# A change to a kernel

A Trainium2 kernel in raw Bass. Each change is traced through the code before it is run; then its result is given, and at the end why.

## The inputs

From the reference program:

~~~python
D_MODEL = 1024
BATCH = 1
SEQ = 1024
DEPTH = 2
GRID_W = 64
CTX_LEN = 256
HEAD_DIM = 64
ROPE_THETA = 10000.0
NORM_EPS = 1e-6
Q_BLOCK = 128
MIX_WIDTH = D_MODEL
A_HEADS = (MIX_WIDTH // 2) // (2 * HEAD_DIM)
A_QK = A_HEADS * 2 * HEAD_DIM
A_VDIM = 2 * HEAD_DIM
A_WIDTH = A_HEADS * A_VDIM
B_HEADS = (MIX_WIDTH // 2) // HEAD_DIM
B_WIDTH = B_HEADS * HEAD_DIM
NA_ROWS = 8
NA_COLS = 16
EVEN_IN = 2 * A_QK + A_WIDTH + 3 * B_WIDTH
C_HEADS = (MIX_WIDTH // 2) // HEAD_DIM
C_KV_HEADS = 2
C_REP = C_HEADS // C_KV_HEADS
C_Q = C_HEADS * HEAD_DIM
C_KV = C_KV_HEADS * HEAD_DIM
WINDOW = 128
D_HEADDIM = 64
D_INNER = MIX_WIDTH // 2
D_HEADS = D_INNER // D_HEADDIM
D_GROUPS = 2
D_HPG = D_HEADS // D_GROUPS
D_STATE = 128
D_CONV = 5
D_XBC = D_INNER + 2 * D_GROUPS * D_STATE
SSD_CHUNK = 128
ODD_IN = C_Q + 2 * C_KV + D_XBC + D_INNER + 2 * D_HEADS
N_EXPERTS = 16
EXPERT_FF = D_MODEL
CAPACITY_FACTOR = 2
~~~

The reference program's inputs, by name, type and shape:

~~~text
x: float32 [1, 1024, 1024]
c: float32 [1, 1024]
ctx: float32 [1, 256, 1024]
c_ctx: float32 [1024]
l0_w_mod: float32 [1024, 6144]
l0_b_mod: float32 [6144]
l0_g_pre_mix: float32 [1024]
l0_g_post_mix: float32 [1024]
l0_g_pre_ffn: float32 [1024]
l0_g_post_ffn: float32 [1024]
l0_w_in: float32 [1024, 3072]
l0_w_out: float32 [1024, 1024]
l0_lam_q1: float32 [64]
l0_lam_k1: float32 [64]
l0_lam_q2: float32 [64]
l0_lam_k2: float32 [64]
l0_subln_g: float32 [128]
l0_rpb: float32 [8, 15, 31]
l0_w_router: float32 [1024, 16]
l0_w_gate: float32 [16, 1024, 1024]
l0_w_up: float32 [16, 1024, 1024]
l0_w_down: float32 [16, 1024, 1024]
l1_w_mod: float32 [1024, 6144]
l1_b_mod: float32 [6144]
l1_g_pre_mix: float32 [1024]
l1_g_post_mix: float32 [1024]
l1_g_pre_ffn: float32 [1024]
l1_g_post_ffn: float32 [1024]
l1_w_in: float32 [1024, 2320]
l1_w_out: float32 [1024, 1024]
l1_sinks: float32 [8]
l1_conv_w: float32 [5, 1, 1024]
l1_conv_b: float32 [1024]
l1_a_log_f: float32 [8]
l1_a_log_b: float32 [8]
l1_dt_bias_f: float32 [8]
l1_dt_bias_b: float32 [8]
l1_d_skip: float32 [8]
l1_gnorm_g: float32 [512]
l1_w_router: float32 [1024, 16]
l1_w_gate: float32 [16, 1024, 1024]
l1_w_up: float32 [16, 1024, 1024]
l1_w_down: float32 [16, 1024, 1024]
~~~

## The kernel

This version passes the check below. Parts that the changes do not touch are left out, as marked.

~~~python
from contextlib import ExitStack
import math
import concourse.bass as bass
from concourse import mybir
F32 = mybir.dt.float32
I32 = mybir.dt.int32
U32 = mybir.dt.uint32
ALU = mybir.AluOpType
ACT = mybir.ActivationFunctionType
AX = mybir.AxisListType
P = 128
BANK = 512
D = 1024
KD = D // P
SEQ, CTX = 1024, 256
NTX, NTC = SEQ // P, CTX // P
NT = NTX + NTC
ROWS = SEQ + CTX
EPS = 1e-6
NEG = -1e30
E = 16
CAPX, CAPC = 2 * SEQ // E, 2 * CTX // E
HD = 64
START = 1
SCALE = HD ** -0.5
class Signals:
    MANY = 120
    def __init__(self, nc, stack):
        self.nc, self.stack, self.ready, self.spent, self.count = nc, stack, [], [], 0
# ... lines 30 to 46 left out
        self.ready, self.spent = self.ready + self.spent, sems
class Stage:
    signals = None
    def __init__(self, nc, name):
        self.nc, self.name, self.stack, self.sems = nc, name, ExitStack(), []
    def __enter__(self):
        return self
    def sb(self, name, shape, dt=F32):
        return self.stack.enter_context(self.nc.sbuf_tensor(f"{self.name}_{name}", shape, dt))
    def ps(self, name, shape, dt=F32):
        return self.stack.enter_context(self.nc.psum_tensor(f"{self.name}_{name}_ps", shape, dt))
    def sem(self, name):
        s = Stage.signals.take()
        self.sems.append(s)
        return s
# ... lines 62 to 70 left out
    def __init__(self, nc, K, name, side=None):
        self.nc, self.K, self.name, self.side, self.stack = nc, K, name, side, ExitStack()
    def __enter__(self):
        return self
    def sb(self, name, shape, dt=F32):
        return self.stack.enter_context(self.nc.sbuf_tensor(f"{self.name}_{name}", shape, dt, side=self.side))
    def sem(self, name):
        return Stage.signals.take()
# ... lines 79 to 82 left out
    def __init__(self, eng, sem):
        self.eng, self.sem, self.before, self.base, self.n = eng, sem, 0, 0, 0
# ... lines 85 to 89 left out
        self.before, self.n, self.per = self.before + self.n, 0, per
# ... lines 91 to 128 left out
        sp = nc.sync
# ... lines 130 to 141 left out
    def __init__(self, nc, st, K, rest, accs, name="mod", places=None, w_in=None):
        self.nc, self.rest, self.accs, self.gate = nc, rest, accs, K.gate
        self.steps = KD * len(rest)
        if places is None:
            w = st.sb(name + "_w", [P, self.SLOTS, THIRD])
            places = [w[:, s, :] for s in range(self.SLOTS)]
        self.places, self.slots = places, len(places)
        self.bias = st.sb(name + "_bias", [P, len(rest), BANK])
        self.rows = st.sb(name + "_rows", [P, len(rest), BANK])
        self.bias_in, self.multiplied, self.added, self.stored = (st.sem(f"{name}_{n}") for n in ("bias_in", "multiplied", "added", "stored"))
        self.w_in = [st.sem(f"{name}_w_in{s}") for s in range(self.slots)] if w_in is None else w_in
# ... lines 153 to 157 left out
    def load_bias(self, eng):
        for a, (_, b_mod, _) in enumerate(self.rest):
            for j in range(GROUPS):
                eng.dma_start(self.bias[strip(j), a, :], b_mod[j * BANK:(j + 1) * BANK].rearrange("(a n) -> a n", a=1).broadcast_to([2, BANK])).then_inc(self.bias_in, 16)
# ... lines 162 to 185 left out
    def __init__(self, nc, K, thirds):
        super().__init__(nc, K, "down_ahead")
        self.thirds = thirds
        self.wd = self.sb("wd", [P, 2, KD, BANK])
        flat = self.wd[:].rearrange("p h k n -> p (h k n)")
        self.places = [flat[:, s * THIRD:(s + 1) * THIRD] for s in range(RestOfModulation.SLOTS)]
        self.w_in = [self.sem(f"mod_w_in{s}") for s in range(len(self.places))]
# ... lines 193 to 199 left out
    def __init__(self, nc, K, proj, rope, subln_g, lam_vectors):
        super().__init__(nc, K, "attn_a_ahead", side="right")
        sb, sem = self.sb, self.sem
        self.rope, self.subln_g, self.lam_vectors = rope, subln_g, lam_vectors
        self.q, self.k, self.qr, self.kr = [sb("q", [P, NT, P])], [sb("k", [P, NT, P])], sb("qr", [P, NTX, P]), sb("kr", [P, NTX, P])
        self.cos, self.sin = sb("cos", [P, NTX, HD]), sb("sin", [P, NTX, HD])
        self.qT, self.kT = [sb("qT", [P, ROWS])], [sb("kT", [P, ROWS])]
        self.g, self.lv = sb("g", [P, P]), sb("lv", [P, 4, HD])
        self.rope_in, self.const_in, self.rope_done, self.t_done, self.t_out, self.dve_step, self.pool_step = (sem(n) for n in (
            "rope_in", "const_in", "rope_done", "t_done", "t_out", "dve_step", "pool_step"))
        self.q_in, self.k_in = ([sem(f"{n}{s}") for s in range(2)] for n in ("q_in", "k_in"))
        self.rows = proj.rearrange("(t p) n -> p t n", p=P)
# ... lines 212 to 231 left out
        which, tiles = self.PREP[at]
# ... lines 233 to 240 left out
        which, tiles = self.PREP[at]
        act.wait_ge(self.t_done, START + at + 1)
        to = (self.qT, self.kT)[which][0][:, tiles[0] * P:(tiles[-1] + 1) * P]
        self.nc.scalar.activation(to, T[at % 2][:, 0:len(tiles), :].rearrange("p a b -> p (a b)"), ACT.Copy,
                                  scale=SCALE if which == 0 else 1.0).then_inc(self.t_out, 1)
def project(nc, K, begun, following, res, mod, w_in, proj, window_bias):
    ROUNDS = w_in.shape[1] // BANK
    SLOTS, ORDER, PAIRS = FirstLoads.SLOTS, FirstLoads.ORDER, FirstLoads.HALF
# ... lines 249 to 253 left out
    with Stage(nc, "proj0") as st:
# ... lines 255 to 259 left out
        rows = st.sb("rows", [P, 3, HALF, PAIRS * P])
# ... lines 261 to 263 left out
        gate, bias, cond_rows = K.gate, ob[:, 1, 0], ob[:, 1, 1]
        tp = [[st.ps(f"tp{s}{h}", [P, 4, P]) for h in range(2)] for s in range(2)]
        X = [st.ps(f"x{s}", [P, BANK]) for s in range(2)]
        Z, W = st.ps("z", [P, BANK]), st.ps("w", [P, BANK])
        T = tp[0]
        acc, cond_turned = W, Z[:].rearrange("p (b r) -> p b r", r=P)
        bias_in, exp_done, silu_done, acc_done, cond_rows_done, cond_turned_done, cleared, vec_done = (
            st.sem(n) for n in ("bias_in", "exp_done", "silu_done", "acc_done", "cond_rows_done", "cond_turned_done", "cleared", "vec_done"))
# ... lines 272 to 276 left out
        copied = st.pool_sem(K, "copied")
# ... lines 278 to 557 left out
class Constants:
    def __init__(self, nc, stack):
# ... lines 560 to 562 left out
        self.gate = stack.enter_context(nc.sbuf_tensor("cond_gate", [P, 2, KD], F32))
# ... lines 564 to 577 left out
    pair = src[:, 0:NTX, :].rearrange("p t (n two) -> p t n two", two=2)
    to = dst[:].rearrange("p t (n two) -> p t n two", two=2)
# ... lines 580 to 585 left out
def differential_attention(nc, K, first, following, proj, layer_idx, out, rest):
    H = 4
    V0 = 2 * BANK
# ... lines 589 to 591 left out
    SLOTS = 3
# ... lines 593 to 598 left out
        first, n = (0, NT) if t < NTX else (NTX, NTC)
        return [list(range(j, min(j + 4, first + n))) for j in range(first, first + n, 4)]
    PREP = first.PREP
# ... lines 602 to 604 left out
    chunk_at, turn_at = [0], [len(PREP)]
# ... lines 606 to 608 left out
    with Stage(nc, "attn_a") as st:
        q, k, qr, kr, cos, sin, qT, kT, g, lv = (
            first.q, first.k, first.qr, first.kr, first.cos, first.sin, first.qT, first.kT, first.g, first.lv)
# ... lines 612 to 624 left out
        nmx = st.sb("nmx", [P, SLOTS, 2])
# ... lines 626 to 628 left out
        S = [[st.ps(f"s{s}{m}", [P, BANK]) for m in range(2)] for s in range(2)]
        T = [st.ps(f"t{s}", [P, 4, P]) for s in range(2)]
        O = st.ps("o", [P, BANK])
        const_in, rope_done, t_done, t_out, q_in, k_in = first.const_in, first.rope_done, first.t_done, first.t_out, first.q_in, first.k_in
        (s_done, r_done, c_done, a_done, o_done, o_out, lam_sum, lam_exp, dve_step, pool_step) = (st.sem(n) for n in (
            "s_done r_done c_done a_done o_done o_out lam_sum lam_exp dve_step pool_step").split())
        v_in = [st.sem(f"v_in{s}") for s in range(2)]
        copied = [st.sem(f"copied{m}") for m in range(2)]
# ... lines 637 to 640 left out
        rows = first.rows
        with nc.Block() as block:
            @block.sync
            def _(sp):
# ... lines 645 to 658 left out
                for h in range(2, H):
                    load_qk(h)
# ... lines 661 to 666 stand in the diff
            def _(pool):
# ... lines 668 to 675 left out
                def normalise(h, first=0, end=NT):
                    s, n = h % 2, end - first
                    part = ob[:, s, first:end]
                    pool.wait_ge(o_out, START + h * NT + end)
# ... lines 680 to 683 left out
                    pool.dma_start(out.rearrange("(t p) n -> p t n", p=P)[:, first:end, h * P:(h + 1) * P], part).then_inc(stored[s], 16)
# ... lines 685 to 690 stand in the diff
                normalise(H - 2)
# ... lines 692 to 694 left out
                for s in range(2):
                    pool.wait_ge(stored[s], 16 * (H // 2) + 32 * s)
            @block.scalar
            def _(act):
                act.wait_ge(lam_sum, START + 1)
                nc.scalar.activation(ls[:], ls[:], ACT.Exp).then_inc(lam_exp, 1)
                def prep_out(h, which, tiles, at):
# ... lines 702 to 709 stand in the diff
                    if n >= SLOTS:
                        act.wait_ge(c_done, START + n - SLOTS + 1)
                    nc.scalar.activation(e[:, s, m, 0:w], e[:, s, m, 0:w], ACT.Exp, bias=nmx[:, s, m:m + 1], scale=-1.0,
                                         accum_out=sums[:, s, m:m + 1]).then_inc(exp_done[m], 1)
# ... lines 714 to 717 left out
                def output(n):
# ... lines 719 to 724 left out
                    nc.scalar.activation(sq[:, n % 2], O[:, 0:P], ACT.Square, scale=r[:, n % 4, 0:1],
                                         accum_out=ms[:, h % 2, t:t + 1]).then_inc(o_out, 1)
# ... lines 727 to 814 left out
            def _(pe):
# ... lines 816 to 863 left out
                for n in range(ITEMS):
# ... lines 865 to 880 left out
                    for j in todo[2:]:
# ... lines 882 to 887 stand in the diff
        self.win = st.sb("win", [GRID, 2, 15 * GRID])
        self.mask = st.sb("mask", [GRID, GRID])
        self.zeroed, self.cleared, self.spread_done, self.masked, self.step = (
            st.sem(n) for n in ("zeroed", "cleared", "spread_done", "masked", "bias_step"))
        self.win_in, self.win_out = ([st.sem(f"{n}{s}") for s in range(2)] for n in ("win_in", "win_out"))
    def clear(self, pool):
        self.nc.gpsimd.memset(self.win[:], 0.0).then_inc(self.zeroed, 1)
    def spread(self, sp):
# ... lines 896 to 898 left out
        for h in range(8):
            last = 1 if h == 7 else 0
            sp.dma_start(table[:, h * 15 * LINE:(h + 1) * 15 * LINE + last], zeros[:, 0:15 * LINE + last]).then_inc(self.cleared, 16)
        sp.wait_ge(self.cleared, START + 128)
        sp.dma_start(table[:, 0:BIASES * LINE].rearrange("w (b l) -> w b l", l=LINE)[:, :, 0:31],
                     self.rpb.rearrange("h r c -> (h r) c").unsqueeze(0).broadcast_to([GRID, BIASES, 31])).then_inc(self.spread_done, 16)
        sp.wait_ge(self.spread_done, START + 16)
# ... lines 906 to 921 stand in the diff
        link(nc.gpsimd.memset(mask[:], 0.0))
        link(nc.gpsimd.affine_select(out=mask[:, 0:48], in_=mask[:, 0:48], compare_op=ALU.is_ge, fill=NEG,
                                     base=8, pattern=[[1, 48]], channel_multiplier=-1))
        link(nc.gpsimd.affine_select(out=mask[:, 16:64], in_=mask[:, 16:64], compare_op=ALU.is_ge, fill=NEG,
                                     base=7 - 16, pattern=[[-1, 48]], channel_multiplier=1))
        for h in range(8):
            pool.wait_ge(self.win_in[h % 2], START + 16 * (h // 2 + 1))
            win = self.win[:, h % 2].rearrange("w (b c) -> w b c", c=GRID)
# ... lines 930 to 937 stand in the diff
        self.rows = proj.rearrange("(t p) n -> p t n", p=P)
# ... lines 939 to 944 stand in the diff
        self.q, self.k = self.sb("q", [P, NT, P]), self.sb("k", [P, NT, P])
        self.q_in, self.k_in = self.sem("q_in"), self.sem("k_in")
        self.rows = proj.rearrange("(t p) n -> p t n", p=P)
    def load_qk(self, sp):
        for h2 in range(2):
            sp.dma_start(self.q[:, 0:NTX, h2 * HD:(h2 + 1) * HD], self.rows[:, 0:NTX, h2 * 4 * HD:(h2 * 4 + 1) * HD]).then_inc(self.q_in, 16)
        sp.dma_start(self.k[:], self.rows[:, :, BANK:BANK + P]).then_inc(self.k_in, 16)
class MixAhead(Ahead):
    def __init__(self, nc, K, n, w_out, w_router, queries):
        super().__init__(nc, K, f"mix{n}_ahead", side="right")
        self.w_out, self.w_router = w_out, w_router
        self.turned = self.sb("turned", [P, KD // 2, queries])
        self.from_turned = range(4, 8) if n == 0 else range(0, 4)
        self.from_rows = range(0, 4) if n == 0 else range(4, 8)
        self.now = [k for k in range(KD) if n == 1 or k != 3]
        self.w = {k: self.sb(f"w{k}", [P, D]) for k in self.now}
        self.w_in = self.sem("w_in")
    def load_chunk(self, eng, k, to, done):
        if k in self.from_rows or self.from_turned[0]:
            eng.dma_start(to[:], self.w_out[k * P:(k + 1) * P, :]).then_inc(done, 16)
        else:
            for m in range(2):
                first = (m * 4 + k) * HD
                eng.dma_start(to[m * HD:(m + 1) * HD, :], self.w_out[first:first + HD, :]).then_inc(done, 16)
# ... lines 969 to 1006 stand in the diff
    Q_PREP = [(0, list(range(j, min(j + 4, NQ)))) for j in range(0, NQ, 4)]
    K_PREP = [(1, list(range(j, min(j + 4, NT)))) for j in range(0, NT, 4)]
    PREP = Q_PREP + K_PREP if near else Q_PREP
    FIRST = [] if near else Q_PREP + K_PREP
    def tile(n):
        return (n + NTX) % NQ if near else n % NQ
# ... lines 1013 to 1015 left out
    chunk_at, turn_at = [0], [len(FIRST)]
    for n in range(ITEMS):
        chunk_at.append(chunk_at[n] + len(chunks(tile(n))))
        turn_at.append(turn_at[n] + len(rounds(tile(n))) + len(prep_of(n)))
    def prepared(i):
        return turn_at[(i - 1) * NQ + len(PREP) + 1] if i else len(FIRST)
# ... lines 1022 to 1035 stand in the diff
        rT = st.sb("rT", [P, 2, P])
        nmx = st.sb("nmx", [P, SLOTS, 2])
# ... lines 1038 to 1040 left out
        S = [[st.ps(f"s{s}{m}", [P, BANK]) for m in range(2)] for s in range(2)]
        T = [st.ps(f"tr{s}", [P, 4, P]) for s in range(3)]
        O = st.ps("o", [P, 2, 2, P])
        (ready, s_done, r_done, rw_done, t_done, o_done, o_out, pool_step, dve_step, const_in) = (st.sem(n) for n in (
            "ready s_done r_done rw_done t_done o_done o_out pool_step dve_step const_in").split())
        q_in, k_in, v_in = ([st.sem(f"{n}{s}") for s in range(2)] for n in ("q_in", "k_in", "v_in"))
# ... lines 1047 to 1049 left out
        copied = [st.sem(f"copied{m}") for m in range(2)]
        exp_done = [st.sem(f"exp_done{m}") for m in range(2)]
# ... lines 1052 to 1082 stand in the diff
                def load_qk(i):
                    s = i % 2
                    if i >= (3 if near else 2):
# ... lines 1086 to 1089 left out
                    else:
                        for h2 in range(2):
                            at = Q0 + (h2 * PAIRS + i) * HD
                            sp.dma_start(q[s][:, 0:NQ, h2 * HD:(h2 + 1) * HD], rows[:, 0:NQ, at:at + HD]).then_inc(q_in[s], 16)
                def load_bias(i):
# ... lines 1095 to 1113 stand in the diff
                    if i + 2 < PAIRS:
                        load_qk(i + 2)
                        if near:
# ... lines 1117 to 1121 left out
            @block.gpsimd
# ... lines 1123 to 1146 stand in the diff
                    pool.sem_inc(ready, 1)
                    def sink_column(n):
                        if n >= SLOTS:
                            for m in range(2):
                                pool.wait_ge(exp_done[m], START + n - SLOTS + 1)
# ... lines 1152 to 1159 stand in the diff
                else:
                    eng.wait_ge(t_done, START + at + 1)
# ... lines 1162 to 1172 stand in the diff
                    s, (first, end) = n % SLOTS, span(tile(n))
                    act.wait_ge(copied[m], START + chunk_at[n + 1])
# ... lines 1175 to 1179 left out
                    nc.scalar.activation(e[:, s, m, first:end], e[:, s, m, first:end], ACT.Exp, bias=nmx[:, s, m:m + 1], scale=-1.0,
                                         accum_out=sums[:, s, m:m + 1]).then_inc(exp_done[m], 1)
                def turned_factor(n):
                    act.wait_ge(o_done, START + n + 1)
# ... lines 1184 to 1191 stand in the diff
                for n in range(AHEAD - 1):
# ... lines 1193 to 1215 left out
            def _(dve):
                link = Link(dve, dve_step)
                def scores(n, j, m):
# ... lines 1219 to 1228 stand in the diff
                    else:
# ... lines 1230 to 1238 stand in the diff
                    if n >= 4:
                        dve.wait_ge(o_out, START + n - 3)
                    nc.vector.reciprocal(r[:, n % 4, :], sums[:, n % SLOTS, :]).then_inc(r_done, 1)
                    dve.wait_ge(r_done, START + n + 1)
                    nc.vector.tensor_copy(rw[:, n % 4], r[:, n % 4, :].unsqueeze(2).to_broadcast([P, 2, HD])).then_inc(rw_done, 1)
# ... lines 1244 to 1256 stand in the diff
                reciprocals(0)
# ... lines 1258 to 1282 left out
            def _(pe):
# ... lines 1284 to 1297 left out
                def score(n, j):
                    i, t = n // NQ, tile(n)
                    at, (c, w) = chunk_at[n] + j, chunks(t)[j]
                    if n % NQ == 0 and j == 0:
                        for s in range(2):
                            after(pe, t_out[s], turned_by(s, prepared(i)))
# ... lines 1304 to 1313 stand in the diff
                    if j == 0:
# ... lines 1315 to 1317 left out
                    for b, (m, c, _, _, _) in enumerate(rounds(tile(n))[j]):
                        mm = nc.tensor.transpose(T[at % 3][:, b, :], e[:, n % SLOTS, m, c:c + P], K.ident[:])
                    mm.then_inc(t_done, 1)
# ... lines 1321 to 1327 stand in the diff
                                         start=first, stop=last)
# ... lines 1329 to 1355 left out
def mix_out(nc, name, K, first, tiles, mixed, mod, g_post, g_pre, res, normed, moe, listed, down=None):
    HALF = KD // 2
    ROWS0 = first.from_rows[0] * P
    STEPS = 7
    PAIRS = tiles // 2
    SEQUENCE = [t for p in range(NTX // 2) for t in (p, p + NTX // 2)] + list(range(NTX, tiles))
    ORDER = list(first.from_turned) + list(first.from_rows)
    left, right = slice(0, BANK), slice(BANK, D)
    with Stage(nc, name) as st:
# ... lines 1365 to 1387 left out
        nmx = st.sb("nmx", [P, 1])
# ... lines 1389 to 1393 left out
        TO = st.ps("to", [P, HALF, P])
        TX = [st.ps(f"tx{h}", [P, 4, P]) for h in range(2)]
        X = [st.ps(f"x{s}", [P, BANK]) for s in range(2)]
        Z, W = st.ps("z", [P, BANK]), st.ps("w", [P, BANK])
# ... lines 1398 to 1813 left out
    def __init__(self, nc, K, n, with_ctx):
        super().__init__(nc, K, f"listed{n}")
        self.lanes = (2 if with_ctx else 1) * self.LANES + E
        self.work = self.sb("work", [self.lanes, self.HALF])
# ... lines 1818 to 1822 left out
        self.nc, self.K, self.with_ctx = nc, K, with_ctx
# ... lines 1824 to 1830 left out
        self.first = st.sb("first", [P, E])
# ... lines 1832 to 1844 left out
    def select(self, dve, link, between=None):
# ... lines 1846 to 1863 left out
        first, second = self.lane(0), self.lane(1)
# ... lines 1865 to 1889 left out
    def __init__(self, nc, K, res, mod, last_mod, g_post, g_pre, w_in, conv_w, conv_b, a_logs, dt_biases):
        super().__init__(nc, K, "front_ahead", side="right")
        self.res, self.mod, self.last_mod, self.g_post, self.g_pre, self.conv_w, self.conv_b = res, mod, last_mod, g_post, g_pre, conv_w, conv_b
        self.a_logs, self.dt_biases = a_logs, dt_biases
        self.w_rows = w_in.rearrange("(k p) n -> p k n", p=P)
        self.xt = self.sb("xt", [P, self.SLOTS, D])
        self.gate, self.gpost = self.sb("gate", [P, 2, D]), self.sb("gpost", [P, D])
        self.shift, self.gain, self.g = self.sb("shift", [P, 2, KD]), self.sb("gain", [P, 2, KD]), self.sb("g", [P, KD])
        self.wk = self.sb("wk", [P, KD, KV + 2 * HEADS_D])
        self.w = self.sb("w", [P, 2, KD, BANK])
        self.cw = self.sb("cw", [P, TAPS + 1, KD])
        self.alog, self.dtb = self.sb("alog", [P, 2 * HEADS_D]), self.sb("dtb", [P, 2 * HEADS_D])
        self.gate_in, self.vec_in, self.wk_in, self.cw_in, self.rate_in = (self.sem(n) for n in ("gate_in", "vec_in", "wk_in", "cw_in", "rate_in"))
        self.xt_in = [self.sem(f"xt_in{s}") for s in range(self.SLOTS)]
        self.w_sem = [self.sem(f"w_in{s}") for s in range(2)]
# ... lines 1905 to 1926 left out
    def __init__(self, nc, K, res, mod, g_post):
        super().__init__(nc, K, "finish_ahead", side="right")
        self.res, self.mod, self.g_post = res, mod, g_post
        self.x = self.sb("x", [P, NTX, D])
        self.gate, self.gpost = self.sb("gate", [P, D]), self.sb("gpost", [P, D])
        self.vec_in, self.x_in = self.sem("vec_in"), self.sem("x_in")
# ... lines 1933 to 1937 left out
def experts(nc, name, K, with_ctx, listed, normed, mod, g_pre, w_gate, w_up, w_down, moe, following, out=None, down=None, last_third=None):
# ... lines 1939 to 2320 left out
    def __init__(self, nc, stack):
        def sb(name, shape):
            return stack.enter_context(nc.sbuf_tensor(f"kept_{name}", shape, F32))
        self.hT = sb("hT", [P, KD, ROWS])
        self.bc = sb("bc", [P, 2 * GROUPS_D, CONV_N])
        self.xb = sb("xb", [P, NT, INNER + GROUPS_D * P])
        self.dt = sb("dt", [P, NT, 2 * HEADS_D])
        self.da = sb("da", [P, NT, 2 * HEADS_D])
        self.tri = sb("tri", [P, 2, P])
# ... lines 2330 to 2332 left out
    PARTS = [(0, BANK, PAD), (BANK, BANK, PAD + BANK), (SEQ, CTX, XLEN + PAD)]
# ... lines 2334 to 2358 left out
        T = [tp[0][0], tp[0][1], tp[1][0]]
# ... lines 2360 to 2617 left out
def scan(nc, K, kept, w_in, proj, d_skip, gnorm_g, rope, out, following):
    H8 = HEADS_D
    each, half, GW = H8 // GROUPS_D, INNER // GROUPS_D, INNER // GROUPS_D
    STEPS = SCAN_STEPS
    FILLS = [(kind, int(t)) for kind, t in ("q0", "q1", "z4", "q2", "q3", "z3", "q4", "q5", "z5", "q6", "z2", "q7", "z6", "z1", "z7", "z0")]
# ... lines 2623 to 2631 left out
    seen, ends = {}, {}
# ... lines 2633 to 2639 left out
    with Stage(nc, "scan") as st:
# ... lines 2641 to 2668 left out
        ST, OF, YD, F = (st.ps(n, [P, BANK]) for n in ("st", "of", "yd", "f"))
# ... lines 2670 to 2677 left out
        w_sem, k_in, q_out, o_out = ([st.sem(f"{n}{s}") for s in range(2)] for n in ("w_in", "k_in", "q_out", "o_out"))
# ... lines 2679 to 2696 left out
        with nc.Block() as block:
# ... lines 2698 to 2883 left out
            def _(pe):
# ... lines 2885 to 2921 left out
                def fill(f, part):
                    kind, t = FILLS[f]
# ... lines 2924 to 2941 left out
def trunk(nc, t, out):
    def dram(name, shape, dt=F32):
        return nc.dram_tensor(name, shape, dt, kind="Internal").ap()
    res = dram("res", (ROWS, D))
    normed = dram("normed", (ROWS, D))
    mixed = dram("mixed", (ROWS, D))
# ... lines 2948 to 2954 stand in the diff
        K = Constants(nc, stack)
        first, *rest = thirds([(t[f"l{n}_w_mod"], t[f"l{n}_b_mod"], mods[n]) for n in range(2)])
        for n in range(2):
# ... lines 2958 to 2960 left out
            if n == 0:
                lam = [layer[f"lam_{v}"] for v in ("q1", "k1", "q2", "k2")]
# ... lines 2963 to 2974 stand in the diff
                    with following:
                        front(nc, K, kept, following, res, projs[n], moe)
                    band_ahead = BandAhead(nc, K, projs[n])
                    scan(nc, K, kept, layer["w_in"], projs[n], layer["d_skip"], layer["gnorm_g"], rope, mixed, band_ahead)
                mix_ahead = MixAhead(nc, K, n, layer["w_out"], layer["w_router"], SEQ)
# ... lines 2980 to 3019 left out
~~~

## The check

Each version is built for the chip and then run in the instruction-level simulator with its race detector on. The run must end, and the outputs must be finite and agree with the reference within bounds. A version can fail by a data race, a semaphore race, a deadlock, NaN or inf, wrong values, a read of memory that it has not written, or a refusal by the build. The simulator fills memory that was never written with NaN and refuses most reads of bytes that still belong to an earlier tile.

## Change 1, to the kernel above

~~~diff
--- before.py
+++ after.py
@@ -661,6 +661,8 @@
                     load_v(h)
                     if h == 2:
                         following.load_qk(sp)
+                        sp.wait_ge(following.cleared, START + 1)
+                        following.load_bias(sp, 0, following.bias, following.bias_in)
                 st.renew(sp)
                 later.store(sp)
             @block.gpsimd
@@ -685,6 +687,7 @@
                 pool.wait_ge(const_in, START + 16 * 5)
                 link(nc.gpsimd.tensor_scalar(g[:], g[:], 1.0 - LAM_INIT, None, ALU.mult))
                 rotate(1, ((q, qr, q_in), (k, kr, k_in)))
+                following.clear_bias(pool)
                 for h in range(2, H):
                     rotate(h, ((q, qr, q_in), (k, kr, k_in)))
                     normalise(h - 2)
@@ -702,8 +705,10 @@
                     act.wait_ge(t_done, START + at + 1)
                     to = (qT, kT)[which][h % 2] if h < H else (following.qT, following.kT)[which]
                     to = to[:, tiles[0] * P:(tiles[-1] + 1) * P]
-                    nc.scalar.activation(to, T[at % 2][:, 0:len(tiles), :].rearrange("p a b -> p (a b)"), ACT.Copy,
-                                         scale=SCALE if which == 0 else 1.0).then_inc(t_out, 1)
+                    here = T[at % 2][:, 0:len(tiles), :].rearrange("p a b -> p (a b)")
+                    if h == H and which == 0 and tiles[0] < NTX:
+                        to, here = following.by_block_of_queries(to), following.by_block_of_queries(here, of_rows=True)
+                    nc.scalar.activation(to, here, ACT.Copy, scale=SCALE if which == 0 else 1.0).then_inc(t_out, 1)
                 def exp(n, m):
                     s, w = n % SLOTS, keys(n % NT)[1]
                     act.wait_ge(copied[m], START + chunk_at[n + 1])
@@ -882,6 +887,12 @@
                         score(ahead, j)
 GRID = 64
 LINE, BIASES = 96, 8 * 15
+ROWS_IN, COLS_IN = 8, 16
+KEY_ROWS, KEY_COLS = 12, 32
+BLOCKS_ACROSS = GRID // COLS_IN
+BIAS_LINE = 15 * KEY_COLS
+KEY_COL0 = [min(max(COLS_IN * c - 8, 0), GRID - KEY_COLS) for c in range(BLOCKS_ACROSS)]
+BIAS_BLOCKS = (0, 1, 3)
 class WindowBias:
     def __init__(self, nc, st, rpb, skewed, lines):
         self.nc, self.rpb, self.skewed, self.lines = nc, rpb, skewed, lines
@@ -906,16 +917,19 @@
         skew = self.skewed[0:GRID * BIASES * LINE].rearrange("(w b l) -> w b l", w=GRID, l=LINE)
         def load(h):
             if h >= 2:
-                sp.wait_ge(self.win_out[h % 2], START + 16 * (h // 2))
+                sp.wait_ge(self.win_out[h % 2], START + 48 * (h // 2))
             sp.dma_start(self.win[:, h % 2].rearrange("w (b c) -> w b c", c=GRID), skew[:, h * 15:(h + 1) * 15, 15:15 + GRID]).then_inc(self.win_in[h % 2], 16)
         load(0)
         for h in range(8):
             if h < 7:
                 load(h + 1)
             sp.wait_ge(self.masked, START + h + 1)
-            sp.dma_start(self.lines[:, h * 15 * GRID:(h + 1) * 15 * GRID], self.win[:, h % 2]).then_inc(self.win_out[h % 2], 16)
+            for j, c in enumerate(BIAS_BLOCKS):
+                sp.dma_start(self.lines[j * COLS_IN:(j + 1) * COLS_IN, h * BIAS_LINE:(h + 1) * BIAS_LINE].rearrange("w (b c) -> w b c", c=KEY_COLS),
+                             self.win[c * COLS_IN:(c + 1) * COLS_IN, h % 2].rearrange("w (b c) -> w b c", c=GRID)[:, :, KEY_COL0[c]:KEY_COL0[c] + KEY_COLS]
+                             ).then_inc(self.win_out[h % 2], 16)
         for s in range(2):
-            sp.wait_ge(self.win_out[s], START + 64)
+            sp.wait_ge(self.win_out[s], START + 192)
     def apply_mask(self, pool):
         nc, mask = self.nc, self.mask
         link = Link(pool, self.step)
@@ -930,8 +944,12 @@
             nc.gpsimd.tensor_tensor(win, win, mask[:].unsqueeze(1).to_broadcast([GRID, 15, GRID]), ALU.add).then_inc(self.masked, 1)
 NEAR_Q = 3 * BANK
 class NearAhead(Ahead):
-    def __init__(self, nc, K, proj):
+    def __init__(self, nc, K, proj, lines):
         super().__init__(nc, K, "near_ahead")
+        self.by_block = lines.rearrange("(b j) (h n) -> j h b n", j=COLS_IN, n=BIAS_LINE)
+        self.bias = self.sb("bias", [P, 2, 2 * len(BIAS_BLOCKS), KEY_ROWS * KEY_COLS])
+        self.cleared = self.sem("cleared")
+        self.bias_in = self.sem("bias_in")
         self.q, self.k = self.sb("q", [P, NT, P]), self.sb("k", [P, NT, P])
         self.qT, self.kT = self.sb("qT", [P, ROWS]), self.sb("kT", [P, ROWS])
         self.q_in, self.k_in = self.sem("q_in"), self.sem("k_in")
@@ -939,6 +957,19 @@
     def load_qk(self, sp):
         sp.dma_start(self.q[:], self.rows[:, :, NEAR_Q:NEAR_Q + P]).then_inc(self.q_in, 16)
         sp.dma_start(self.k[:], self.rows[:, :, NEAR_Q + BANK:NEAR_Q + BANK + P]).then_inc(self.k_in, 16)
+    def by_block_of_queries(self, half, of_rows=False):
+        return half.rearrange("p (r c w) -> p r c w" if of_rows else "p (c r w) -> p r c w", c=BLOCKS_ACROSS, w=COLS_IN)
+    def clear_bias(self, pool):
+        self.nc.gpsimd.memset(self.bias[:], NEG).then_inc(self.cleared, 1)
+    def load_bias(self, eng, i, to, done):
+        for half in range(2):
+            for r in range(ROWS_IN):
+                row = ROWS_IN * half + r
+                seen = min(max(row - 4, 0), 8)
+                at, rel = (seen - 4 * half) * KEY_COLS, (seen - row + 7) * KEY_COLS
+                for h2 in range(2):
+                    eng.dma_start(to[r * COLS_IN:(r + 1) * COLS_IN, h2, 3 * half:3 * half + 3, at:at + 8 * KEY_COLS],
+                                  self.by_block[:, 2 * i + h2, :, rel:rel + 8 * KEY_COLS]).then_inc(done, 16)
 class BandAhead(Ahead):
     def __init__(self, nc, K, proj):
         super().__init__(nc, K, "band_ahead", side="right")
@@ -969,38 +1000,42 @@
     def load_weights(self, sp):
         for k in self.now:
             self.load_chunk(sp, k, self.w[k], self.w_in)
-def local_attention(nc, K, kind, proj, lines=None, sinks=None, first=None, following=None):
+def local_attention(nc, K, kind, proj, sinks=None, first=None, following=None):
     near = kind == "near"
     PAIRS = 4
-    NL = 5 if near else 3
+    NL = 3
     W = NL * P + CTX
     NQ = NT if near else NTX
     ITEMS = PAIRS * NQ
     AHEAD = 3
     SLOTS = 4
-    CLASSES = 5 if near else 3
     HEADS = 2 if near else 1
+    VT = 4 * BLOCKS_ACROSS + NTC if near else NT
     BUFS = 2 if near else 1
     Q0, K0, V0 = (NEAR_Q, NEAR_Q + BANK, NEAR_Q + 2 * BANK) if near else (0, 512, 640)
     BIG = 3.0e38
     def start(t):
         return min(max(t - NL // 2, 0), NTX - NL)
     def bias_class(t):
-        if t >= NTX:
-            return 0
-        return {0: 0, 1: 1, 6: 3, 7: 4}.get(t, 2) if near else {0: 0, 7: 2}.get(t, 1)
+        if near:
+            half, c = divmod(t, BLOCKS_ACROSS)
+            return 3 * half + (0, 1, 1, 2)[c]
+        return {0: 0, 7: 2}.get(t, 1)
     def span(t):
         return (0, W) if t < NTX else (NL * P, W)
     def chunks(t):
         first, end = span(t)
+        if near:
+            return ([(0, NL * P)] if first == 0 else []) + [(NL * P, CTX)]
         return [(c, min(BANK, end - c)) for c in range(first, end, BANK)]
     def runs(t, c, w):
         local = [(c, start(t) * P + c, min(c + w, NL * P) - c)] if c < NL * P else []
         ctx = max(c, NL * P)
         return local + ([(ctx, SEQ + ctx - NL * P, c + w - ctx)] if c + w > ctx else [])
     def rounds(t):
-        seen = [(c * P, start(t) + c) for c in range(NL)] if t < NTX else []
-        seen += [(NL * P + c * P, NTX + c) for c in range(NTC)]
+        half, across = divmod(t, BLOCKS_ACROSS)
+        seen = [(c * P, 4 * across + half + c if near else start(t) + c) for c in range(NL)] if t < NTX else []
+        seen += [(NL * P + c * P, VT - NTC + c) for c in range(NTC)]
         every = [(m, c, vt, n == 0, n == len(seen) - 1) for n, (c, vt) in enumerate(seen) for m in range(2)]
         return [every[j:j + 4] for j in range(0, len(every), 4)]
     MOST = 2 * (NL + NTC)
@@ -1022,14 +1057,14 @@
     def turned_by(engine, at):
         return (at + 1 - engine) // 2
     with Stage(nc, "attn_" + kind) as st:
-        v = st.sb("v", [P, BUFS, NT, P])
+        v = st.sb("v", [P, BUFS, VT, P])
         if near:
             q, k = [first.q, st.sb("q", [P, NT, P])], [first.k, st.sb("k", [P, NT, P])]
             qT, kT = [first.qT, st.sb("qT", [P, ROWS])], [first.kT, st.sb("kT", [P, ROWS])]
         else:
             q, k = [first.q, st.sb("q1", [P, NT, P])], [first.k]
             qT, kT = [st.sb(f"qT{s}", [P, NQ * P]) for s in range(2)], [st.sb("kT", [P, ROWS])]
-        bias = st.sb("bias", [P, BUFS, HEADS, CLASSES, W])
+        bias = [first.bias, st.sb("bias", [P, 2, 2 * len(BIAS_BLOCKS), NL * P])] if near else [st.sb("bias", [P, HEADS, 3, W])]
         e = st.sb("e", [P, SLOTS, 2, W + 1])
         aT = st.sb("aT", [P, MOST, P])
         turned_out = following.turned
@@ -1052,31 +1087,11 @@
         t_out = [st.sem(f"t_out{s}") for s in range(2)]
         rows = proj.rearrange("(t p) n -> p t n", p=P)
         if near:
-            bias_in = [[st.sem(f"bias_in{s}{cls}") for cls in range(CLASSES)] for s in range(2)]
-            PARTS = [(h2, cls, a) for h2 in range(2) for cls in range(CLASSES) for a in range(2)]
+            bias_in = [first.bias_in, st.sem("bias_in")]
         else:
             sunk = st.sem("sunk")
             sink = st.sb("sink", [P, 2, PAIRS])
             nsink = st.sb("nsink", [P, 2, PAIRS])
-        def bias_rows(cls, a):
-            t = {0: 0, 1: 1, 2: 2, 3: 6, 4: 7}[cls]
-            row = 2 * t + a
-            first = min(max(row - 4, 0), 8)
-            return first - 2 * start(t), first - row + 7
-        def outside(eng, link, engine, s):
-            for cls in range(CLASSES):
-                for a in range(2):
-                    at = bias_rows(cls, a)[0]
-                    for x, y in ((0, at * GRID), ((at + 8) * GRID, NL * P)):
-                        if y > x:
-                            link(engine.memset(bias[a * GRID:(a + 1) * GRID, s, :, cls, x:y], NEG))
-        def bias_parts(eng, i, parts):
-            s = i % 2
-            for h2, cls, a in parts:
-                at, rel = bias_rows(cls, a)
-                first = (i * 2 * 15 + h2 * 15 + rel) * GRID
-                eng.dma_start(bias[a * GRID:(a + 1) * GRID, s, h2, cls, at * GRID:(at + 8) * GRID],
-                              lines[:, first:first + 8 * GRID]).then_inc(bias_in[s][cls], 16)
         with nc.Block() as block:
             @block.sync
             def _(sp):
@@ -1095,19 +1110,25 @@
                     if i >= 2:
                         for m in range(2):
                             sp.wait_ge(copied[m], START + chunk_at[(i - 1) * NQ])
-                    bias_parts(sp, i, PARTS if i else PARTS[:len(PARTS) // 2])
+                    first.load_bias(sp, i, bias[i % 2], bias_in[i % 2])
                 def load_v(i):
                     if i >= 2:
                         sp.wait_ge(o_done, START + (i - 1) * NQ)
-                    sp.dma_start(v[:, i % 2], rows[:, :, V0 + i * P:V0 + (i + 1) * P]).then_inc(v_in[i % 2], 16)
+                    heads = slice(V0 + i * P, V0 + (i + 1) * P)
+                    sp.dma_start(v[:, i % 2, VT - NTC:VT], rows[:, NTX:NT, heads]).then_inc(v_in[i % 2], 16)
+                    grid = proj[0:SEQ, heads].rearrange("(g a w) n -> a w g n", g=4, w=GRID)
+                    for c in range(BLOCKS_ACROSS):
+                        for a in range(4):
+                            sp.dma_start(v[a * KEY_COLS:(a + 1) * KEY_COLS, i % 2, 4 * c:4 * c + 4],
+                                         grid[a, KEY_COL0[c]:KEY_COL0[c] + KEY_COLS]).then_inc(v_in[i % 2], 16)
                 if not near:
                     sp.dma_start(sink[:], sinks.rearrange("(a h j) -> a h j", a=1, h=2).broadcast_to([P, 2, PAIRS])).then_inc(const_in, 16)
                     sp.dma_start(v[:, 0], rows[:, :, V0:V0 + P]).then_inc(v_in[0], 16)
                     load_qk(1)
                 else:
                     load_v(0)
-                    load_bias(0)
                     load_qk(1)
+                    sp.wait_ge(ready, START + 1)
                     load_bias(1)
                     load_v(1)
                 for i in range(PAIRS):
@@ -1123,24 +1144,20 @@
             def _(pool):
                 link = Link(pool, pool_step)
                 if near:
-                    for s in range(2):
-                        link(nc.gpsimd.memset(bias[:, s, :, :, NL * P:W], 0.0))
-                        pool.sem_inc(ready, 1)
-                    outside(pool, link, nc.gpsimd, 1)
-                    pool.sem_inc(ready, 1)
+                    nc.gpsimd.memset(bias[1][:], NEG).then_inc(ready, 1)
                 else:
-                    link(nc.gpsimd.memset(bias[:], 0.0))
+                    link(nc.gpsimd.memset(bias[0][:], 0.0))
                     def after_query(cls, c):
-                        link(nc.gpsimd.affine_select(out=bias[:, 0, 0, cls, c * P:(c + 1) * P], in_=bias[:, 0, 0, cls, c * P:(c + 1) * P],
+                        link(nc.gpsimd.affine_select(out=bias[0][:, 0, cls, c * P:(c + 1) * P], in_=bias[0][:, 0, cls, c * P:(c + 1) * P],
                                                      compare_op=ALU.is_ge, fill=NEG, base=0, pattern=[[-1, P]], channel_multiplier=1))
                     def before_query(cls, c):
-                        link(nc.gpsimd.affine_select(out=bias[:, 0, 0, cls, c * P:(c + 1) * P], in_=bias[:, 0, 0, cls, c * P:(c + 1) * P],
+                        link(nc.gpsimd.affine_select(out=bias[0][:, 0, cls, c * P:(c + 1) * P], in_=bias[0][:, 0, cls, c * P:(c + 1) * P],
                                                      compare_op=ALU.is_ge, fill=NEG, base=0, pattern=[[1, P]], channel_multiplier=-1))
                     after_query(0, 1)
-                    link(nc.gpsimd.memset(bias[:, 0, 0, 0, 2 * P:3 * P], NEG))
+                    link(nc.gpsimd.memset(bias[0][:, 0, 0, 2 * P:3 * P], NEG))
                     before_query(1, 0)
                     after_query(1, 2)
-                    link(nc.gpsimd.memset(bias[:, 0, 0, 2, 0:P], NEG))
+                    link(nc.gpsimd.memset(bias[0][:, 0, 2, 0:P], NEG))
                     before_query(2, 1)
                     pool.wait_ge(const_in, START + 16)
                     link(nc.gpsimd.tensor_scalar(nsink[:], sink[:], -1.0, None, ALU.mult))
@@ -1152,8 +1169,7 @@
                         nc.gpsimd.tensor_copy(e[:, n % SLOTS, :, W:W + 1], nsink[:, :, n // NQ:n // NQ + 1]).then_inc(sunk, 1)
                     for n in range(ITEMS):
                         sink_column(n)
-            def copy_turned(eng, at, to, tiles, scale):
-                here = T[at % 3][:, 0:tiles, :].rearrange("p a b -> p (a b)")
+            def copy_turned(eng, at, to, here, scale):
                 if at % 2 == 0:
                     eng.wait_ge(t_done, START + at + 1)
                     nc.scalar.activation(to, here, ACT.Copy, scale=scale).then_inc(t_out[0], 1)
@@ -1162,11 +1178,15 @@
                     nc.vector.tensor_scalar(to, here, scale, None, ALU.mult).then_inc(t_out[1], 1)
             def prep_out(eng, i, which, tiles, at):
                 to = (qT[i % 2], kT[i % BUFS])[which][:, tiles[0] * P:(tiles[-1] + 1) * P]
-                copy_turned(eng, at, to, len(tiles), SCALE if which == 0 else 1.0)
+                here = T[at % 3][:, 0:len(tiles), :].rearrange("p a b -> p (a b)")
+                if near and which == 0 and tiles[0] < NTX:
+                    to, here = first.by_block_of_queries(to), first.by_block_of_queries(here, of_rows=True)
+                copy_turned(eng, at, to, here, SCALE if which == 0 else 1.0)
             def turned(eng, n, j):
                 seen = rounds(tile(n))[j]
                 to = aT[:, 4 * j:4 * j + len(seen), :].rearrange("p a b -> p (a b)")
-                copy_turned(eng, turn_at[n] + j, to, len(seen), 1.0)
+                at = turn_at[n] + j
+                copy_turned(eng, at, to, T[at % 3][:, 0:len(seen), :].rearrange("p a b -> p (a b)"), 1.0)
             @block.scalar
             def _(act):
                 def exp(n, m):
@@ -1184,8 +1204,6 @@
                     if n >= 2:
                         act.wait_ge(o_out, START + n - 1)
                     nc.scalar.activation(rT[:, n % 2, :], O[:, n % 2, 1, :], ACT.Copy).then_inc(rT_done, 1)
-                if near:
-                    bias_parts(act, 0, PARTS[len(PARTS) // 2:])
                 for at, (which, tiles) in enumerate(FIRST):
                     if at % 2 == 0:
                         prep_out(act, 0, which, tiles, at)
@@ -1219,10 +1237,10 @@
                     s, (c, w) = n % SLOTS, chunks(tile(n))[j]
                     i, pair = chunk_at[n] + j, n // NQ
                     dve.wait_ge(s_done, START + i + 1)
-                    if n % NQ == 0 and j == 0 and m == 0 and pair < (2 if near else PAIRS):
-                        dve.wait_ge(ready, START + (1, 3)[pair] if near else START + 1)
-                    if near and tile(n) in (0, 1, 2, 6, 7) and j == 0 and m == 0:
-                        dve.wait_ge(bias_in[pair % 2][bias_class(tile(n))], START + 16 * 4 * (pair // 2 + 1))
+                    if not near and n % NQ == 0 and j == 0 and m == 0:
+                        dve.wait_ge(ready, START + 1)
+                    if near and tile(n) == 0 and j == 0 and m == 0:
+                        dve.wait_ge(bias_in[pair % 2], START + 16 * 4 * ROWS_IN * (pair // 2 + 1))
                     if j >= 1:
                         dve.wait_ge(copied[m], START + i)
                         first = nmx[:, s, m:m + 1]
@@ -1230,9 +1248,13 @@
                         first = BIG if near else nsink[:, m, pair:pair + 1]
                         if n >= SLOTS:
                             dve.wait_ge(t_done, START + turn_at[n - SLOTS] + len(rounds(tile(n - SLOTS))))
-                    nc.vector.tensor_tensor_reduce(e[:, s, m, c:c + w], S[i % 2][m][:, 0:w],
-                                                   bias[:, pair % BUFS, m % HEADS, bias_class(tile(n)), c:c + w], -1.0, first,
-                                                   ALU.add, ALU.min, nmx[:, s, m:m + 1]).then_inc(copied[m], 1)
+                    if near and c:
+                        nc.vector.tensor_scalar(e[:, s, m, c:c + w], S[i % 2][m][:, 0:w], -1.0, nmx[:, s, m:m + 1] if j else None,
+                                                ALU.mult, ALU.min, accum_out=nmx[:, s, m:m + 1]).then_inc(copied[m], 1)
+                    else:
+                        nc.vector.tensor_tensor_reduce(e[:, s, m, c:c + w], S[i % 2][m][:, 0:w],
+                                                       bias[pair % BUFS][:, m % HEADS, bias_class(tile(n)), c:c + w], -1.0, first,
+                                                       ALU.add, ALU.min, nmx[:, s, m:m + 1]).then_inc(copied[m], 1)
                 def reciprocals(n):
                     for m in range(2):
                         dve.wait_ge(exp_done[m], START + n + 1)
@@ -1244,13 +1266,16 @@
                 def output(n):
                     i, t = n // NQ, tile(n)
                     dve.wait_ge(rT_done, START + n + 1)
-                    nc.vector.tensor_tensor(turned_out[:, i, t * P:(t + 1) * P], O[:, n % 2, 0, :], rT[:, n % 2, :], ALU.mult).then_inc(o_out, 1)
+                    to, here, by = turned_out[:, i, t * P:(t + 1) * P], O[:, n % 2, 0, :], rT[:, n % 2, :]
+                    if near and t < NTX:
+                        half, c = divmod(t, BLOCKS_ACROSS)
+                        to = turned_out[:, i, half * BANK:(half + 1) * BANK].rearrange("p (r c w) -> p c r w", c=BLOCKS_ACROSS, w=COLS_IN)[:, c]
+                        here, by = (x.rearrange("p (r w) -> p r w", w=COLS_IN) for x in (here, by))
+                    nc.vector.tensor_tensor(to, here, by, ALU.mult).then_inc(o_out, 1)
                 for at, (which, tiles) in enumerate(FIRST):
                     if at % 2 == 1:
                         prep_out(dve, 0, which, tiles, at)
                 for n in range(AHEAD):
-                    if near and n == NTC:
-                        outside(dve, link, nc.vector, 0)
                     for j in range(len(chunks(tile(n)))):
                         scores(n, j, 0)
                         scores(n, j, 1)
@@ -1304,10 +1329,15 @@
                     if at >= 2:
                         for m in range(2):
                             pe.wait_ge(copied[m], START + at - 1)
+                    half, across = divmod(t, BLOCKS_ACROSS)
                     for to, first, width in runs(t, c, w):
                         for m in range(2):
-                            mm = nc.tensor.matmul(S[at % 2][m][:, to - c:to - c + width], qT[i % 2][m * HD:(m + 1) * HD, t * P:(t + 1) * P],
-                                                  kT[i % BUFS][m * HD:(m + 1) * HD, first:first + width], start=True, stop=True)
+                            out, seen = S[at % 2][m][:, to - c:to - c + width], kT[i % BUFS][m * HD:(m + 1) * HD, first:first + width]
+                            if near and c == 0:
+                                out = out.rearrange("p (r w) -> p r w", w=KEY_COLS)
+                                seen = kT[i % BUFS][m * HD:(m + 1) * HD, 0:SEQ].rearrange("p (r w) -> p r w", w=GRID)[
+                                    :, 4 * half:4 * half + KEY_ROWS, KEY_COL0[across]:KEY_COL0[across] + KEY_COLS]
+                            mm = nc.tensor.matmul(out, qT[i % 2][m * HD:(m + 1) * HD, t * P:(t + 1) * P], seen, start=True, stop=True)
                     mm.then_inc(s_done, 1)
                 def turn_round(n, j):
                     at = turn_at[n] + j
@@ -1321,7 +1351,7 @@
                 def weigh_values(n, j):
                     i, at = n // NQ, turn_at[n] + j
                     if n % NQ == 0 and j == 0:
-                        pe.wait_ge(v_in[i % BUFS], START + 16 * (i // 2 + 1 if near else 1))
+                        pe.wait_ge(v_in[i % BUFS], START + 16 * (1 + 4 * BLOCKS_ACROSS) * (i // 2 + 1) if near else START + 16)
                     pe.wait_ge(t_out[at % 2], START + at // 2 + 1)
                     for b, (m, _, vt, first, last) in enumerate(rounds(tile(n))[j]):
                         mm = nc.tensor.matmul(O[m * HD:(m + 1) * HD, n % 2, 0, :], v[:, i % BUFS, vt, m * HD:(m + 1) * HD], aT[:, 4 * j + b, :],
@@ -2948,7 +2978,7 @@
     moe = dram("moe", (ROWS, D))
     mods = [dram(f"mod{n}", (2, 6 * D)) for n in range(2)]
     projs = [dram(f"proj{n}", (ROWS, t[f"l{n}_w_in"].shape[1])) for n in range(2)]
-    skewed, lines = dram("skewed", (GRID * (BIASES * LINE + 1),)), dram("lines", (GRID, BIASES * GRID))
+    skewed, lines = dram("skewed", (GRID * (BIASES * LINE + 1),)), dram("lines", (len(BIAS_BLOCKS) * COLS_IN, 8 * BIAS_LINE))
     rope = (t["rope_cos"], t["rope_sin"])
     with ExitStack() as stack, nc.allow_non_contiguous_dma(reason="vectors are spread over the partitions, and weights read in column blocks"):
         Stage.signals = Signals(nc, stack)
@@ -2963,12 +2993,12 @@
                 with FirstLoads(nc, K, (t["x"][0], t["ctx"][0]), t["c"], t["c_ctx"], first, layer["w_in"], layer["g_pre_mix"]) as proj_ahead:
                     attn_ahead = AttentionAhead(nc, K, projs[n], rope, layer["subln_g"], lam)
                     project(nc, K, proj_ahead, attn_ahead, res, mods[n], layer["w_in"], projs[n], (layer["rpb"], skewed, lines))
-                near_ahead = NearAhead(nc, K, projs[n])
+                near_ahead = NearAhead(nc, K, projs[n], lines)
                 with attn_ahead:
                     differential_attention(nc, K, attn_ahead, near_ahead, projs[n], n, mixed, rest[:2])
                 mix_ahead = MixAhead(nc, K, n, layer["w_out"], layer["w_router"], ROWS)
                 with near_ahead:
-                    local_attention(nc, K, "near", projs[n], lines=lines, first=near_ahead, following=mix_ahead)
+                    local_attention(nc, K, "near", projs[n], first=near_ahead, following=mix_ahead)
             else:
                 with ExitStack() as shared:
                     kept = Kept(nc, shared)
~~~

### Trace

1. The hunks in order.
 - attn_a `sp`: at `h == 2`, after the next stage's q/k load, a wait on `following.cleared`, then 32 bias DMAs.
 - attn_a `pool`: `following.clear_bias` after `rotate(1, ...)`.
 - attn_a `prep_out`: for `h == H`, query tiles go to `following.qT` in block order.
 - Constants: `KEY_COL0`, `BIAS_BLOCKS`, `BIAS_LINE` = 480.
 - `WindowBias`: three stores per head, `win_out` counts 48 and 192.
 - `NearAhead`: `bias` [P,2,6,384], semaphores `cleared` and `bias_in`, two view helpers.
 - `local_attention` geometry: NL 3, W 640, VT 18, new `chunks`, `rounds`, `bias_class`.
 - Buffers: `v`, and `bias` as a list. `bias_in` becomes one semaphore per slot.
 - `load_v`: 17 DMAs. `ready` now gates `load_bias(1)`.
 - Pool: one memset for near; band indices renamed.
 - `copy_turned` takes `here`. ACT's bias load is removed.
 - DVE `scores`: new waits and a `tensor_scalar` path; `output` uses a block view.
 - PE: strided keys, new `v_in` count.
 - `trunk`: `lines` is (48, 3840).

2. Column geometry. `KEY_COL0` is [0, 8, 24, 32]. For c=1, columns 16..31 have windows starting at 8..23 and ending at 38 at most, inside 8..39. For c=2, starts 24..39 end at 54, inside 24..55. For c=0, starts 0..7 end at 22. For c=3, starts 40..48 end at 63, inside 32..63. Blocks 1 and 2 both begin 8 columns into their key range, and neither clamps, so sharing class 1 is sound. `(0, 1, 1, 2)[c]` matches stored blocks (0,1,3).

3. Row geometry in `load_bias`. Row 0: seen 0, at 0, rel 7·32. Row 7: seen 3, at 96, rel 3·32, its last key row being 10. Row 8: seen 4, at 0, rel 3·32. Row 15: seen 8, at 4·32 = 128, rel 0, ending at 384. All fit in 384 and 480. The destination is [16, 3, 256]; the source `by_block[:, 2 * i + h2, :, rel:...]` has j=16, b=3, n=256. Row `(b j)` is exactly where `spread` writes block j's 16 partitions. Unaligned start partitions occur only in DMAs.

4. `WindowBias` counts. Each head adds 3·16 = 48 to `win_out[h % 2]`. `load(2)` waits 48, after head 0. `load(7)` waits 144, after heads 1, 3, 5. The last wait is 4·48 = 192. `lines` is therefore complete before project's stage ends, and attn_a reads it later.

5. Can `sp.wait_ge(following.cleared, START + 1)` close a cycle? Pool reaches the clear after `rotate(1, ...)`, which needs head 1 loads; the visible loop for `sp` begins at h=2, so those precede. `rotate(2, ...)`, which needs `load_qk(2)`, comes after the clear, and head 3 loads are needed later still. No cycle in the printed lines. The memset increments `cleared` on completion, so the 32 DMAs are ordered behind the NEG fill.

6. Query reordering. `here` holds four tiles, 512 columns: natural order (r c w) with 8·4·16. `to` is (c r w). Both views are p r c w, three free dims, within the 4-D operand layout the Trainium skill's SBUF page gives. Column `half*512 + c*128 + r*16 + w` is then tile t = 4·half + c, partition r·16 + w, the bias row order. The local `Q_PREP` groups are [0..3], [4..7], [8,9], and the last is not reordered. attn_a's `PREP` is left out; `T` holds four tiles, and its printed helper divides image and context tiles into these groups.

7. Scores. `chunks` gives (0,384),(384,256) for image tiles and (384,256) for context tiles, so chunk counts per tile stay 2 and 1. PE: `out` is 12·32 = 384 columns in one bank; keys for half 1 use rows 4..15, in range. Context tiles with half=2 never enter `c == 0`. `kT` stays in natural order since only `which == 0` is permuted.

8. Values. `"(g a w) n -> a w g n"`: row 4g+a, partition a·32+w, slot 4c+g. Chunk k of tile (half, across) covers rows 4(half+k).., hence vt = 4·across+half+k, at most 15. Context uses 16, 17. Band: VT-NTC+c = 8+c as before. All 18 slots are filled by 16 block DMAs and one context DMA: 17·16 = 272, the waited `16 * (1 + 4 * BLOCKS_ACROSS)`; pair 2 waits 544. `load_v(2)` is held by `o_done` of pair 0, so the two fills never mix.

9. Bias waits. 2·8·2 = 32 DMAs give 512 = `16 * 4 * ROWS_IN`. `tile(n) = (n+8) % 10`, so n=0,1 are context and n=2 is tile 0; DVE waits there, and only image tiles read `bias`. Slot 1: Pool memset, `ready`, `sp` waits START+1, DMAs, `bias_in[1]`; the untouched NEG parts are ordered through the same chain. `load_bias(2)` waits `copied[m]` for all of pair 0. Both branches of `scores` increment `copied[m]` once, so that count holds (18 per pair). Pair 2 waits 1024, whose first half was already consumed. Is any removed `ready` count still awaited? Near DVE no longer waits on it, and band keeps START+1.

10. The added `nc.vector.tensor_scalar(..., -1.0, nmx if j else None, ALU.mult, ALU.min, accum_out=nmx)`. If operand 2 also clamped the elements, `e` would be min(-S, old nmx) and the exponentials would be wrong. If op1 is the reduction and operand 2 its seed, e = -S and nmx is the running minimum, matching the neighbouring reduce. The call with `None` and `ALU.min` has meaning only in the second reading, since no second elementwise operand exists. The Trainium skill states that `tensor_scalar` has an accumulator form but not how op1 is used there. This remains the largest doubt. Ordering: j=1 first waits `copied[m]` ≥ START+i, so `nmx` from chunk 0 has landed before the scalar read, as the Vector engine page's stale-scalar warning demands. `exp` waits `chunk_at[n + 1]`.

11. Rounds. Ten entries give 4, 4, 2; `aT` has MOST=10. Context tiles give one round of 4. `turn_at` is derived from `rounds`, so `T[at % 3]` and `t_out` counts follow. PE's main loop is left out, but it is driven by the same lists, and band already runs three rounds.

12. `output`. `"p (r c w) -> p c r w"` then `[:, c]` writes r stride 64, w 1, at natural tokens; inputs are viewed r·16+w. Two free dims each; one source is PSUM and the other, `rT`, is SBUF. Band takes the old path. The name `first` is rebound only inside `scores`, `score` and `exp`, not in `prep_out` or `load_bias`, so the closure still sees the ahead object.

13. Space. Local near loses: bias was 2·2·5·896·4 = 71,680 bytes and is now 2·18,432; `v` grows 8,192 and `e` shrinks 8,192. attn_a gains 18,432 bytes; its total cannot be formed because allocations are left out. Semaphores: ten `bias_in` go and three come.

14. Geometry, counts and orders all close. Remaining doubts are the seeded accumulator in step 10 (wrong values) and attn_a space (refusal). The riskiest new access is DVE's read of `first.bias`, closed by `dve.wait_ge(bias_in[pair % 2], START + 16 * 4 * ROWS_IN * (pair // 2 + 1))`. The forecast is a pass.

Verdict before the run: it passes the check (chance of passing: 77 in 100).

### Result

The version passed the check. It also gave the right result on a Trainium2 chip.

## Why change 1 passed

A near version failed with a semaphore race:

~~~text
SemaphoreRace: PE (I-7907) waits for semaphore $203 signal103 >= 17, which can be met by SP (I-6298) (incremented it to 17) and also by SP (I-6314) (incremented it to 273): on hardware the wait may pass after either.
~~~

From that version to this one:

~~~diff
--- before.py
+++ after.py
@@ -706,6 +706,8 @@
                     to = (qT, kT)[which][h % 2] if h < H else (following.qT, following.kT)[which]
                     to = to[:, tiles[0] * P:(tiles[-1] + 1) * P]
-                    nc.scalar.activation(to, T[at % 2][:, 0:len(tiles), :].rearrange("p a b -> p (a b)"), ACT.Copy,
-                                         scale=SCALE if which == 0 else 1.0).then_inc(t_out, 1)
+                    here = T[at % 2][:, 0:len(tiles), :].rearrange("p a b -> p (a b)")
+                    if h == H and which == 0 and tiles[0] < NTX:
+                        to, here = following.by_block_of_queries(to), following.by_block_of_queries(here, of_rows=True)
+                    nc.scalar.activation(to, here, ACT.Copy, scale=SCALE if which == 0 else 1.0).then_inc(t_out, 1)
                 def exp(n, m):
                     s, w = n % SLOTS, keys(n % NT)[1]
@@ -956,4 +958,6 @@
         sp.dma_start(self.q[:], self.rows[:, :, NEAR_Q:NEAR_Q + P]).then_inc(self.q_in, 16)
         sp.dma_start(self.k[:], self.rows[:, :, NEAR_Q + BANK:NEAR_Q + BANK + P]).then_inc(self.k_in, 16)
+    def by_block_of_queries(self, half, of_rows=False):
+        return half.rearrange("p (r c w) -> p r c w" if of_rows else "p (c r w) -> p r c w", c=BLOCKS_ACROSS, w=COLS_IN)
     def clear_bias(self, pool):
         self.nc.gpsimd.memset(self.bias[:], NEG).then_inc(self.cleared, 1)
@@ -1177,6 +1181,5 @@
                 here = T[at % 3][:, 0:len(tiles), :].rearrange("p a b -> p (a b)")
                 if near and which == 0 and tiles[0] < NTX:
-                    to = to.rearrange("p (c r w) -> p r c w", c=BLOCKS_ACROSS, w=COLS_IN)
-                    here = here.rearrange("p (r c w) -> p r c w", c=BLOCKS_ACROSS, w=COLS_IN)
+                    to, here = first.by_block_of_queries(to), first.by_block_of_queries(here, of_rows=True)
                 copy_turned(eng, at, to, here, SCALE if which == 0 else 1.0)
             def turned(eng, n, j):
@@ -1349,5 +1352,5 @@
                     i, at = n // NQ, turn_at[n] + j
                     if n % NQ == 0 and j == 0:
-                        pe.wait_ge(v_in[i % BUFS], START + 16 * (i // 2 + 1 if near else 1))
+                        pe.wait_ge(v_in[i % BUFS], START + 16 * (1 + 4 * BLOCKS_ACROSS) * (i // 2 + 1) if near else START + 16)
                     pe.wait_ge(t_out[at % 2], START + at // 2 + 1)
                     for b, (m, _, vt, first, last) in enumerate(rounds(tile(n))[j]):
~~~

The place most easily broken is the count on `v_in`. `load_v` used to issue one DMA per pair; it now issues one context DMA and `BLOCKS_ACROSS` times 4 = 16 block DMAs, all incrementing `v_in[i % 2]` by 16. That is 17·16 = 272 per fill. The passing line waits `START + 16 * (1 + 4 * BLOCKS_ACROSS) * (i // 2 + 1)`: 273 for pairs 0 and 1, 545 for pairs 2 and 3. `load_v(2)` waits `o_done` of pair 0 first, so the fills do not mix.

The near version kept `START + 16 * (i // 2 + 1)`, which is 17 for pair 0. The message names that value: PE waits for `>= 17`, met by SP's increment to 17 and also by SP's later one to 273 = 1 + 272. The wait could pass with one DMA's worth of increments while 16 loads were outstanding. The rule behind the message, for DMA increments such as these: one that a wait does not count must be ordered after the wait or after the increments that it counts, and the later DMAs of one fill were ordered after neither. The Trainium skill's DMA page gives the ground: only the full count means all data landed.

The near version also lacked the block reordering in attn_a's `prep_out`, so pair 0's queries would stay in natural order against block-ordered biases and keys: wrong values likely, not run to that point.

The trace in hindsight. The forecast was right. Step 8 decided it: 17·16 = 272 per fill and 544 in all for pair 2 recount correctly, with `START` = 1 giving 273 and 545. Step 6 closed the second difference, the query reordering in attn_a.

A false claim, step 12: `first` is not rebound "only inside `scores`, `score` and `exp`", since `chunks` (`first, end = span(t)`) and `weigh_values` (`for b, (m, _, vt, first, last)`) rebind it too. Those names are local to each function, so the conclusion about the closure holds. Step 9's "(18 per pair)" recounts: per `m`, a pair has eight image tiles of two chunks and two context tiles of one, 8·2 + 2 = 18.

The pass rules out step 10's reading in which operand 2 clamps the elements, and settles step 13's space in attn_a. Steps 5 and 6 leaned on left-out loops and `PREP`; step 11 on PE's main loop.

To carry over. When one load is split into several DMAs on the same semaphore, recount the increments per fill and check that every consumer's wait names the full total for each buffer reuse.
